# A change to a kernel

A Trainium2 kernel in raw Bass. Each change is traced through the code before it is run; then its result is given, and at the end why.

## The inputs

From the reference program:

~~~python
D_MODEL = 1024
BATCH = 1
SEQ = 256
DEPTH = 2
GRID_W = 64
CTX_LEN = 256
N_MIXERS = 3
MOD_CHUNKS = 6
NORM_EPS = 1e-6
SGU_CHUNK = 128
SGU_WIDTH = 2 * D_MODEL
SGU_GROUPS = 8
SGU_GROUP_DIM = SGU_WIDTH // SGU_GROUPS
POOL_WINDOWS = (2, 4, 8, 16)
POOL_WIDTH = D_MODEL
POOL_GROUPS = len(POOL_WINDOWS)
POOL_GROUP_DIM = POOL_WIDTH // POOL_GROUPS
HEAD_DIM = 128
N_Q_HEADS = D_MODEL // HEAD_DIM
N_KV_HEADS = 2
Q_PER_KV = N_Q_HEADS // N_KV_HEADS
AXIS_DIM = HEAD_DIM // 2
ROPE_THETA = 10000.0
ATTN_BLOCK = 128
PEER_HEADS = 8
PEER_KEYS = 128
PEER_EXPERTS = PEER_KEYS * PEER_KEYS
PEER_TOPK = 16
PEER_QDIM = 256
PEER_HALF = PEER_QDIM // 2
PEER_CHUNK = 128
kernel_name = 'hybrid_diffusion_sgu_pool_gqa_peer'
_drawn_inputs = setup_inputs
def setup_inputs(seed: int = 0) -> dict:
    key = jax.random.key(seed)
    ks = iter(jax.random.split(key, 32))
    def nrm(shape, scale):
        return jax.random.normal(next(ks), shape, jnp.float32) * scale
    d = D_MODEL
    n_sgu = len(range(0, DEPTH, N_MIXERS))
    n_pool = len(range(1, DEPTH, N_MIXERS))
    n_attn = len(range(2, DEPTH, N_MIXERS))
    qkv_w = (N_Q_HEADS + 2 * N_KV_HEADS) * HEAD_DIM
    return {
        'x': nrm((BATCH, SEQ, d), 1.0),
        'c': nrm((BATCH, d), 1.0),
        'ctx': nrm((BATCH, CTX_LEN, d), 1.0),
        'c_ctx': nrm((d,), 1.0),
        'ada_w': nrm((DEPTH, d, MOD_CHUNKS * d), 0.5 * d ** -0.5),
        'ada_b': nrm((DEPTH, MOD_CHUNKS * d), 0.02),
        'norm1_g': 1.0 + nrm((DEPTH, d), 0.05),
        'norm2_g': 1.0 + nrm((DEPTH, d), 0.05),
        'sgu_w_in': nrm((n_sgu, d, 2 * SGU_WIDTH), d ** -0.5),
        'sgu_v_gain': 1.0 + nrm((n_sgu, SGU_WIDTH), 0.05),
        'sgu_w_s': nrm((n_sgu, SGU_GROUPS, SGU_CHUNK, SGU_CHUNK), SGU_CHUNK ** -0.5),
        'sgu_b_s': 1.0 + nrm((n_sgu, SGU_GROUPS, SGU_CHUNK), 0.05),
        'sgu_w_out': nrm((n_sgu, SGU_WIDTH, d), SGU_WIDTH ** -0.5),
        'pool_w_in': nrm((n_pool, d, POOL_WIDTH), d ** -0.5),
        'pool_w_grp': nrm((n_pool, POOL_GROUPS, POOL_GROUP_DIM, POOL_GROUP_DIM), POOL_GROUP_DIM ** -0.5),
        'pool_scale': 1.0 + nrm((n_pool, POOL_WIDTH), 0.05),
        'pool_w_out': nrm((n_pool, POOL_WIDTH, d), POOL_WIDTH ** -0.5),
        'attn_w_qkv': nrm((n_attn, d, qkv_w), d ** -0.5),
        'attn_q_gain': 1.0 + nrm((n_attn, HEAD_DIM), 0.05),
        'attn_k_gain': 1.0 + nrm((n_attn, HEAD_DIM), 0.05),
        'attn_w_o': nrm((n_attn, N_Q_HEADS * HEAD_DIM, d), (N_Q_HEADS * HEAD_DIM) ** -0.5),
        'peer_w_q': nrm((DEPTH, d, PEER_HEADS * PEER_QDIM), d ** -0.5),
        'peer_k1': nrm((DEPTH, PEER_HEADS, PEER_KEYS, PEER_HALF), PEER_HALF ** -0.5),
        'peer_k2': nrm((DEPTH, PEER_HEADS, PEER_KEYS, PEER_HALF), PEER_HALF ** -0.5),
        'peer_u': nrm((DEPTH, PEER_EXPERTS, d), d ** -0.5),
        'peer_v': nrm((DEPTH, PEER_EXPERTS, d), PEER_HEADS ** -0.5),
        'final_gain': 1.0 + nrm((d,), 0.05),
    }
def setup_inputs(seed=0):
    import zlib
    import numpy as np
    out = dict(_drawn_inputs(seed))
    spreads = {}
    factors = {'norm2_g': 2.966, 'sgu_v_gain': 4.01, 'sgu_b_s': 4.168, 'pool_scale': 4.04}
    for name, (base, spread) in spreads.items():
        noise = np.random.default_rng([zlib.crc32(name.encode()), seed]).standard_normal(out[name].shape)
        drawn = base * np.exp(spread * noise) if base else spread * noise
        out[name] = __import__('jax').numpy.asarray(drawn.astype(out[name].dtype))
    for name, factor in factors.items():
        out[name] = (out[name] * factor).astype(out[name].dtype)
    return out
~~~

## The kernel

This version passes the check below. Parts that the changes do not touch are left out, as marked.

~~~python
from contextlib import ExitStack
import concourse.bass as bass
import numpy as np
from concourse import mybir
P = 128
D = 1024
KT = D // P
T = 256
TT = T // P
LAYERS = 2
CHUNKS = 6
EPS = 1e-6
SGU_W = 2048
SGU_FT = SGU_W // P
# ... lines 15 to 22 left out
RAW = 4
BANKS = 4
HALF = 512
BAND = KEYS // 2
# ... lines 27 to 32 left out
BASE = {}
TOTAL = 0
for _name, _layer, _tiles in STREAM:
    BASE[_name, _layer] = TOTAL
    TOTAL += _tiles
def build(nc, xt_d, c_d, ada_d, adab_d, n1_d, n2_d, fg_d, w_in_d, vg_d, ws_d, bs_d, w_out_d, p_in_d, p_grp_d,
# ... lines 39 to 43 left out
    stream_dram = {("w_v", 0): w_in_d[SGU_FT:2 * SGU_FT], ("w_u", 0): w_in_d[0:SGU_FT], ("w_out", 0): w_out_d,
                   ("p_in", 1): p_in_d, ("p_out", 1): p_out_d}
    for layer in range(LAYERS):
# ... lines 47 to 49 left out
    ctx = ExitStack()
    with ctx:
        def sb(name, shape, dt=fp32, at=None):
            return (at or ctx).enter_context(nc.sbuf_tensor(name, shape, dt))
        def sem(name):
            return ctx.enter_context(nc.semaphore(name))
        XT = sb("XT", [P, KT, T])
        with ExitStack() as one:
            raw = [sb(f"raw{s}", [P, KT * P], at=one) for s in range(RAW)]
        wL = [sb(f"wL{s}", [P, KT * P], f32r) for s in range(RAW)]
        wH = [sb(f"wH{s}", [P, KT * P], f32r) for s in range(RAW)]
# ... lines 61 to 64 left out
        hH, hL = hX[:, :, 0, :], hX[:, :, 1, :]
# ... lines 66 to 71 left out
        with ExitStack() as one:
            oneE = sb("oneE", [P, GRP, BAND], fp16, at=one)
            oneA0 = sb("oneA0", [P, GRP, 2, BAND], fp16, at=one)
            selK = sb("selK", [P, 2, T, 2], bf16, at=one)
        with ExitStack() as one:
            iota = sb("iota", [P, KEYS], at=one)
# ... lines 78 to 85 stand in the diff
        adab = sb("adab", [P, LAYERS * CHUNKS * KT])
        n1 = sb("n1", [P, LAYERS * KT])
        n2 = sb("n2", [P, LAYERS * KT])
        fg = sb("fg", [P, KT])
        vg = sb("vg", [P, SGU_FT])
        ps = sb("ps", [P, KT])
        csT = sb("csT", [P, KT])
        gs = sb("gs", [P, 5, KT])
        eps = sb("eps", [P, 1])
        mean_w = sb("mean_w", [P, P])
        ident = sb("ident", [P, P])
# ... lines 97 to 101 left out
        inv = sb("inv", [P, TT])
        cond = sb("cond", [P, D])
        selG = sb("selG", [P, T, 2, 2], fp16)
        with ExitStack() as mix:
            UV = sb("UV", [P, 32, T], at=mix)
# ... lines 107 to 109 left out
            sq = sb("sq", [P, KT, T], at=mix)
# ... lines 111 to 118 left out
        with ExitStack() as ad:
            ada_f = [sb(f"ada_f{x}", [P, D], at=ad) for x in range(16)]
        with ExitStack() as ad:
            sb("under_ada_m", [P, 112 * T], at=ad)
            ada_m = [sb(f"ada_m{x}", [P, D], at=ad) for x in range(4)]
# ... lines 124 to 130 left out
            S = sb("S", [P, TT, 2 * HEADS, KEYS], at=tk)
# ... lines 132 to 141 left out
            zsum = sb("zsum", [P, TT * HEADS], at=tk)
        with ExitStack() as rr:
            R = sb("R", [P, EXP_TILES, T], at=rr)
        with ExitStack() as oo:
# ... lines 146 to 152 stand in the diff
        s_keys = sem("s_keys")
        s_small = sem("s_small")
        s_const = sem("s_const")
        s_silu = sem("s_silu")
# ... lines 157 to 159 left out
        s_hl = sem("s_hl")
        s_sum = sem("s_sum")
        s_query = sem("s_query")
        s_query_sum = sem("s_query_sum")
# ... lines 164 to 170 stand in the diff
        s_l0 = sem("s_l0")
        s_l1 = sem("s_l1")
        s_low = sem("s_low")
        s_low_p = sem("s_low_p")
        s_pe = sem("s_pe")
# ... lines 176 to 182 left out
        s_rstd = sem("s_rstd")
        s_first_l = sem("s_first_l")
        s_xn = sem("s_xn")
        s_hf = sem("s_hf")
        s_hH = sem("s_hH")
        s_hin = sem("s_hin")
# ... lines 189 to 193 left out
        s_sv = sem("s_sv")
# ... lines 195 to 226 left out
        def modcol(layer, chunk, j=0, n=KT):
            at = (layer * CHUNKS + chunk) * KT + j
            return mod[:, at:at + n]
# ... lines 230 to 234 left out
        small_loads = [(n2[:, :], n2_d), (fg[:, :], fg_d), (vg[:, :], vg_d), (ps[:, :], ps_d), (bs[:, :, :], bs_d),
                       (ws[:, :, :], ws_d)]
        BIAS, SMALL = 16 * len(bias_loads), 16 * len(small_loads)
        NORMS = 2 * LAYERS + 1
        ADA_FRONT, ADA_U0, ADA_V0, ADA_U1 = 2 * KT, 5 * KT, 6 * KT, 11 * KT
# ... lines 240 to 247 stand in the diff
        QUERY_NARROW, QUERY_WIDE = 3, 13
        ACT_PER_LAYER = QUERY_NARROW + EXP_TILES
        SEARCH = BAND
        NARROW = 4
# ... lines 252 to 268 left out
        def _(sp):
            def load(src, base, i, s, first=False):
                if not first:
                    sp.wait_ge(s_pe, 4 * i + (base + s - 3))
                tile = src[s] if first else src[ds(4 * i + s, 1)]
                sp.dma_start(raw[s % RAW][:, :], tile).then_inc(s_raw[s % RAW], 16)
            def load_ada(place, m):
                sp.wait_ge(s_acc, m - len(place) + 1)
# ... lines 277 to 313 stand in the diff
                src, base = stream_dram[name, layer], BASE[name, layer]
                done = 0
                if name == "w_q":
                    for s in range(4):
                        load(src, base, 0, s)
                    if layer == 0:
                        sp.wait_ge(s_mixed, SGU_FT)
                    else:
                        sp.wait_ge(s_pooled, PG)
                    sp.wait_ge(s_raw[0], 4 * base + 16)
                    sp.dma_start(spare[:, :], src[4]).then_inc(s_raw[0], 16)
# ... lines 325 to 351 left out
            for p in range(4):
                sp.wait_ge(s_hf, p + 1)
                sp.dma_start(out_d[:, 2 * p:2 * p + 2, :], hf[:, 2 * p:2 * p + 2, :]).then_inc(s_out, 16)
            sp.wait_ge(s_out, 64)
        @block.gpsimd
        def _(pool):
            pool.memset(ident[:, :], 0.0).then_inc(s_const, 1)
            pool.memset(mean_w[:, :], 1.0 / D).then_inc(s_const, 1)
# ... lines 360 to 363 left out
            pool.affine_select(out=ident[:, :], in_=ident[:, :], compare_op=ALU.not_equal, fill=1.0, base=0,
                               pattern=[[-1, P]], channel_multiplier=1).then_inc(s_const, 1)
            def low_second(base, i, s, n=1, place=None):
# ... lines 367 to 372 stand in the diff
                    nc.gpsimd.tensor_tensor(wL[t % RAW][:, at:at + HALF], raw[t % RAW][:, at:at + HALF],
                                            wH[t % RAW][:, at:at + HALF].bitcast(fp32), ALU.subtract).then_inc(s_first_l, 1)
            def low_whole(base, i, s):
                pool.wait_ge(s_h, 4 * i + (base + s + 1))
                nc.gpsimd.tensor_tensor(wL[s % RAW][:, :], raw[s % RAW][:, :], wH[s % RAW][:, :].bitcast(fp32),
                                        ALU.subtract).then_inc(s_low_p, 1)
# ... lines 379 to 393 stand in the diff
                    pool.wait_ge(s_l1, BASE["w_q", 1] - HALVES[1])
                for t in range(16):
                    low_second(BASE["w_q", layer], 0, t, place=spare if t == 4 else None)
                with pool.Fori(0, SEARCH // 4) as i:
                    for s in range(4):
                        low_whole(end, i, s)
                if layer == 0:
                    pool.wait_ge(s_h, BASE["p_in", 1] + 3)
                    pool.wait_ge(s_acc, ADA_U1)
                    pool.dma_start(UV[:, 0:8, :], p_grp_d).then_inc(s_late, 16)
                    pool.wait_ge(s_pe, BASE["v", 0] + 116)
# ... lines 405 to 407 left out
        def _(act):
            def split_high(base, i, s, place=None):
                act.wait_ge(s_raw[s % RAW], 16 * i + (base + s) // 4 * 16 + 16)
                nc.scalar.activation(wH[s % RAW][:, :], (place or raw[s % RAW])[:, :], ACT.Copy).then_inc(s_h, 1)
            def ahead(base, i, s):
                split_high(base, i, s + 3)
# ... lines 414 to 419 left out
            def high_h(n, k):
                act.wait_ge(s_xn, KT * n + k + 1)
                nc.scalar.activation(hH[:, k, :], sq[:, k, :], ACT.Identity,
                                     bias=modcol(n // 2, 3 * (n % 2), k, 1)).then_inc(s_hH, 1)
# ... lines 424 to 430 left out
            def gated_high(f, count):
                act.wait_ge(s_gf, count)
                nc.scalar.activation(gH[:, f, :], UV[:, SGU_FT + f, :], ACT.Copy).then_inc(s_gH, 1)
# ... lines 434 to 437 left out
            for dst, src in bias_loads:
                act.dma_start(dst, src).then_inc(s_bias, 16)
            act.wait_ge(s_first, 16)
            nc.scalar.activation(csT[:, :], csT[:, :], ACT.Silu).then_inc(s_silu, 1)
            act.wait_ge(s_const, 5)
# ... lines 443 to 473 stand in the diff
                    def tokens_squared(g):
                        for c in range(TT):
                            act.wait_ge(s_bank_a, 4 + 4 * g + 2 * c + 2)
# ... lines 477 to 491 stand in the diff
                            tokens_squared(3)
                            act.wait_ge(s_ssq, 1)
                            nc.scalar.activation(vstd[:, :], ssum[:, :], ACT.Sqrt, bias=eps[:, :], scale=1.0 / SGU_W)\
                                .then_inc(s_vstd, 1)
                        ahead(W_U, t // 4, t % 4)
                        act.wait_ge(s_pe, W_U + t + 1)
                        nc.scalar.activation(UV[:, t, :], ring[t % 4][:, 0:T], ACT.Gelu).then_inc(s_bank_a, 1)
                        for f in HIGH_AT.get(t, ()):
                            gated_high(f, f + 1)
                    gated_high(14, 15)
# ... lines 502 to 507 stand in the diff
                                ahead(W_OUT, j // 2, 2 * (j % 2) + kk)
                            if j == 0 and kk:
                                warm_root()
# ... lines 511 to 515 left out
                else:
# ... lines 517 to 522 left out
                    def tile_out(j):
                        act.wait_ge(s_pe, base + j + 1)
# ... lines 525 to 639 left out
                last = BAND // 4 - 1
# ... lines 641 to 657 left out
                last = BAND // 4 - 1
# ... lines 659 to 676 left out
                for tt in range(TT):
                    nc.scalar.activation(otok[:, tt, 0:512], O[2 * tt][:, :], ACT.Copy).then_inc(s_oc_a, 1)
                act.wait_ge(s_pe, base + EXP_TILES)
                nc.scalar.activation(otok[:, 1, 512:1024], O[3][:, :], ACT.Copy).then_inc(s_oc_a, 1)
# ... lines 681 to 685 left out
        def _(dve):
            steps = [0]
            def step(ins):
                steps[0] += 1
                ins.then_inc(s_vstep, 1)
                return steps[0]
# ... lines 692 to 700 stand in the diff
                                        ALU.subtract).then_inc(s_l0, 4)
            def low_tile(base, i, s):
                dve.wait_ge(s_h, 4 * i + (base + s + 1))
                nc.vector.tensor_tensor(wL[s % RAW][:, :], raw[s % RAW][:, :], wH[s % RAW][:, :].bitcast(fp32),
                                        ALU.subtract).then_inc(s_low, 1)
            def ahead(base, i, s):
                low_first(base, i, s + 2)
            def ahead_whole(base, i, s):
                low_tile(base, i, s + 2)
# ... lines 710 to 721 stand in the diff
                last = step(nc.vector.tensor_tensor(mod[:, lo:hi], mod[:, lo:hi], adab[:, lo:hi], ALU.add))
                after(last)
                if unit is not None:
                    last = step(nc.vector.tensor_scalar(mod[:, lo:hi], mod[:, lo:hi], unit, None, ALU.mult))
                for m in norms:
                    gain = (n1, n2)[m % 2]
                    last = step(nc.vector.scalar_tensor_tensor(gs[:, m, :], modcol(m // 2, 3 * (m % 2) + 1), 1.0,
                                                               gain[:, m // 2 * KT:m // 2 * KT + KT], ALU.add, ALU.mult))
                after(last)
            def inverse_root(n):
                dve.wait_ge(s_std, TT * (n + 1))
                nc.vector.reciprocal(inv[:, :], std[:, :]).then_inc(s_inv, 1)
            def scaled(n, k):
                nc.vector.scalar_tensor_tensor(sq[:, k, :], XT[:, k, :], gs[:, n, k:k + 1], O[2][:, 0:T], ALU.mult,
                                               ALU.mult).then_inc(s_xn, 1)
            def low_h(n, k):
                dve.wait_ge(s_hH, KT * n + k + 1)
                nc.vector.scalar_tensor_tensor(hL[:, k, :], sq[:, k, :], modcol(n // 2, 3 * (n % 2), k, 1),
                                               hH[:, k, :].bitcast(fp32), ALU.add, ALU.subtract).then_inc(s_hin, 1)
            def norm(n):
                inverse_root(n)
                dve.wait_ge(s_rstd, n + 1)
                if n == NORMS - 1:
                    for k in range(KT):
                        ins = nc.vector.scalar_tensor_tensor(hf[:, k, :], XT[:, k, :], fg[:, k:k + 1], O[2][:, 0:T], ALU.mult,
# ... lines 747 to 765 left out
            def window_ready(g):
                def ends(row):
                    return row.rearrange("p (b e) -> p b e", e=PAD)[:, 0:T // PAD:T // PAD - 1, :]
                place, hi_t, lo_t = window(0), ends(window(1)), ends(window(2))
# ... lines 770 to 776 left out
                after(step(nc.vector.tensor_scalar(lo_t, ends(place), -half, 0.0, ALU.add, ALU.max)))
                after(step(nc.vector.tensor_tensor(hi_t, hi_t, lo_t, ALU.subtract)))
                step(nc.vector.reciprocal(ends(window(3 + g)), hi_t))
            nc.vector.memset(tick[:, 1:2], 0.0).then_inc(s_bank_v, 4)
            nc.vector.memset(tick[:, 2:3], 0.0).then_inc(s_bank_a, 4)
# ... lines 782 to 810 stand in the diff
                if layer == 0:
                    m = ADA_FRONT
                    def gate_tile(f):
                        dve.wait_ge(s_mixed, f + 1)
                        g = f // (SGU_FT // SGU_G)
                        nc.vector.scalar_tensor_tensor(
                            hf[:, f % 8, :].rearrange("p (c t) -> p c t", c=TT),
                            O[f % 4][:, 0:T].rearrange("p (c t) -> p c t", c=TT), vg[:, f:f + 1],
                            bs[:, g:g + 1, :].to_broadcast([P, TT, P]), ALU.mult, ALU.add).then_inc(s_sv, 1)
                    def gate_by(f):
                        dve.wait_ge(s_sv, f + 1)
                        dve.wait_ge(s_bank_a, 4 + SGU_FT + f + 1)
                        nc.vector.tensor_tensor(UV[:, SGU_FT + f, :], hf[:, f % 8, :], UV[:, f, :], ALU.mult)\
                            .then_inc(s_gf, 1)
                    def gated_low(f):
                        dve.wait_ge(s_gH, f + 1)
# ... lines 827 to 834 stand in the diff
                            dve.wait_ge(s_vc, 8)
                            nc.vector.tensor_reduce(ssum[:, :], ssq[:, :].rearrange("p (c f) -> p c f", c=TT), AX.X,
                                                    ALU.add).then_inc(s_ssq, 1)
                        if t == 1:
                            dve.wait_ge(s_small, SMALL)
                            dve.wait_ge(s_vstd, 1)
                            after(step(nc.vector.reciprocal(ssum[:, :], vstd[:, :])))
                            for c in range(TT):
                                nc.vector.tensor_scalar(wsn[:, c, :], ws[:, :, :].rearrange("p g t -> p (g t)"),
                                                        ssum[:, c:c + 1], None, ALU.mult).then_inc(s_vn, 1)
# ... lines 845 to 852 left out
                        for f in LOW_AT.get(t, ()):
                            gated_low(f)
                    gate_by(14)
# ... lines 856 to 870 stand in the diff
                        dve.wait_ge(s_pe, W_OUT + 4 * (j // 2) + 3 + j % 2)
                        residual(0, 2, j, ring[j % 4]).then_inc(s_bank_v, 1)
                else:
# ... lines 874 to 879 left out
                    def pooled_low(n):
                        dve.wait_ge(s_gH, SGU_FT + n + 1)
                        f = POOL_ORDER[n]
                        nc.vector.scalar_tensor_tensor(gL[:, n, :], pool_bank(n)[:, 0:T], ps[:, f:f + 1],
                                                       gH[:, n, :].bitcast(fp32), ALU.mult, ALU.subtract).then_inc(s_gL, 1)
# ... lines 885 to 1180 left out
                dve.wait_ge(s_pe, base + EXP_TILES)
                nc.vector.tensor_copy(otok[:, 0, 512:1024], O[1][:, :]).then_inc(s_oc_v, 1)
                for j in range(KT):
                    if j % 2 == 0:
                        dve.wait_ge(s_ot, layer * 4 + j // 2 + 1)
                    residual(layer, 5, j, ring[j // 2], j % 2).then_inc(s_res, 1)
# ... lines 1187 to 1190 left out
        def _(pe):
            mm = nc.tensor.matmul
            def tile_product(base, i, s, bank, xH, xL, k0=0, first=True, last=True, pairs=None, whole=None, by_pool=None):
                if whole is not None:
                    pe.wait_ge(s_low, 4 * i + (base - WHOLE[whole] + s + 1))
# ... lines 1196 to 1202 stand in the diff
                    a, b = wH[s % RAW][:, k * P:k * P + P], wL[s % RAW][:, k * P:k * P + P]
                    mm(bank[:, 0:T], a, xH[:, k0 + k, :], start=(first and k == 0), stop=False)
                    mm(bank[:, 0:T], a, xL[:, k0 + k, :], start=False, stop=False)
                    ins = mm(bank[:, 0:T], b, xH[:, k0 + k, :], start=False, stop=(last and k == KT - 1))
                ins.then_inc(s_pe, 1)
            def first_tiles(base, n, emptied, before, count):
                def high(t, k):
                    mm(ring[t][:, 0:T], wH[t][:, k * P:k * P + P], hH[:, k, :], start=(k == 0), stop=False)
                    mm(ring[t][:, 0:T], wL[t][:, k * P:k * P + P], hH[:, k, :], start=False, stop=False)
                def low(t, k):
                    ins = mm(ring[t][:, 0:T], wH[t][:, k * P:k * P + P], hL[:, k, :], start=False, stop=(k == KT - 1))
                    if k == KT - 1:
                        ins.then_inc(s_pe, 1)
                def weights(half, tiles):
                    pe.wait_ge((s_l0, s_l1)[half], base - HALVES[base >= BASE["p_in", 1]] + tiles)
                for t in range(count):
                    pe.wait_ge(emptied, before + t + 1)
                for k in range(KT):
# ... lines 1221 to 1230 left out
                    pe.wait_ge(s_hin, KT * n + k + 1)
                    for t in range(2):
                        low(t, k)
                if count > 2:
                    weights(1, 3)
                    for k in range(4, KT):
                        high(2, k)
                        low(2, k)
            def gate_block(g, s, kk):
# ... lines 1240 to 1250 stand in the diff
                    mm(gate_bank(g, tt)[:, :], a, low, start=False, stop=False)
                if g == 0:
                    pe.wait_ge(s_hin, k + 1)
                for tt in range(TT):
                    ins = mm(gate_bank(g, tt)[:, :], hL[:, k, tt * P:tt * P + P], high, start=False, stop=(k == KT - 1))
                if kk:
                    ins.then_inc(s_pe, 1)
            def stage(name, layer, emptied, before, lo=0, hi=None, **made):
                base = BASE[name, layer]
                tiles = {n: t for n, l, t in STREAM}[name]
                with pe.Fori(lo // 4, (tiles if hi is None else hi) // 4) as i:
                    for s in range(4):
                        pe.wait_ge(emptied, 4 * i + (before + s + 1))
                        tile_product(base, i, s, ring[s], hH, hL, **made)
            def mean(n, j):
                pe.wait_ge(s_sq, KT * n + j + 1)
                for tt in range(TT):
# ... lines 1268 to 1277 stand in the diff
                for _ in range(n):
                    mm((ring[3] if bank is None else bank)[:, 0:P], mean_w[:, :], ident[:, :], start=True, stop=True)
            def mix_tile(f):
                if f == 0:
                    pe.wait_ge(s_vn, TT)
                if f >= 4:
                    pe.wait_ge(s_sv, f - 3)
                for c in range(TT):
                    ins = mm(O[f % 4][:, c * P:c * P + P], vtok[:, c, f * P:f * P + P],
                             wsn[:, c, f // (SGU_FT // SGU_G) * P:f // (SGU_FT // SGU_G) * P + P], start=True, stop=True)
                ins.then_inc(s_mixed, 1)
            def group_product(n):
# ... lines 1290 to 1296 left out
                for kk in range(2):
                    at, k = (2 * f + kk) * P, f // 2 * 2 + kk
                    ins = mm(pool_bank(n)[:, 0:T], wg[:, at:at + P], vtok[:, 0, k * T:k * T + T],
                             start=(kk == 0), stop=(kk == 1))
                ins.then_inc(s_pg, 1)
            def scores(layer, j):
# ... lines 1303 to 1309 left out
                for tt in range(TT):
                    ins = mm(score_bank(b, tt)[:, j % 4 * P:j % 4 * P + P], UV[:, j, tt * P:tt * P + P],
                             keys[:, j % 2, j // 2, :], start=True, stop=True)
                    if j % 4 == 3:
                        ins.then_inc(s_sc, 1)
# ... lines 1315 to 1321 stand in the diff
            keep_clock(6)
# ... lines 1323 to 1337 stand in the diff
                        for f in MIX_AT.get(t, ()):
                            mix_tile(f)
                    for t in range(2 * KT):
                        i, s = t // 4, t % 4
                        j, kk = 2 * i + s % 2, s // 2
# ... lines 1343 to 1350 left out
                        if t == 13:
                            pe.wait_ge(s_sv, SGU_FT)
                else:
# ... lines 1354 to 1356 left out
                    def out_blocks(j, lo, hi):
                        for k in range(lo, hi):
# ... lines 1359 to 1365 left out
                            ins = mm(ring[j % 4][:, 0:T], b, gH[:, k, :], start=False, stop=(k == KT - 1))
# ... lines 1367 to 1389 left out
                    for j in range(2, KT):
                        pe.wait_ge(s_bank_v, 2 * KT + j + 1)
                        tile_product(BASE["p_out", 1], j // 4, j % 4, ring[j % 4], gH, gL)
                        mean(3, j - 2)
                if layer == 0:
# ... lines 1395 to 1400 stand in the diff
                spread(n)
                keep_clock(5)
                before = ACT_EVACS + ACT_PER_LAYER * layer + QUERY_NARROW
# ... lines 1404 to 1408 left out
                def query_product(i, s):
                    base, bank = BASE["w_q", layer], ring[s]
                    for k in range(KT):
                        if k % 4 == 0:
                            pe.wait_ge((s_l0, s_l1)[k // 4], base - HALVES[layer] + 4 * i + s + 1)
                        mm(bank[:, :], wH[s][:, k * P:k * P + P], hX[:, k, :, :].rearrange("p two t -> p (two t)"),
                           start=(k == 0), stop=False)
                        ins = mm(bank[:, 0:T], wL[s][:, k * P:k * P + P], hH[:, k, :], start=False, stop=(k == KT - 1))
                    ins.then_inc(s_pe, 1)
                first_tiles(BASE["w_q", layer], n, s_bank_a, before - QUERY_NARROW, QUERY_NARROW)
# ... lines 1419 to 1426 left out
                def grids(i, x, band):
                    pe.wait_ge(s_one, 2 * i + ((2 * layer + band) * NGRP + x + 1))
                    for t in range(GRP):
                        grid = (O, ring)[band][x][:, t * BAND:(t + 1) * BAND]
                        for part in range(2):
                            ins = mm(grid, oneB[x][:, t, :], oneA[x][:, t, part, :], start=(part == 0), stop=(part == 1))
                    ins.then_inc(s_grid, 1)
                def wide_product(base, i, s, bank, lows, made):
                    pe.wait_ge(lows, 4 * i + (base - made + s + 1))
                    for k in range(KT):
                        mm(bank[:, :], wH[s][:, k * P:k * P + P], hX[:, k, :, :].rearrange("p two t -> p (two t)"),
                           start=(k == 0), stop=False)
                        ins = mm(bank[:, 0:T], wL[s][:, k * P:k * P + P], hH[:, k, :], start=False, stop=(k == KT - 1))
# ... lines 1440 to 1451 left out
                for a in range(3):
                    for tt in range(TT):
                        ins = nc.tensor.transpose(O[a][:, tt * P:tt * P + P], sel[:, a, tt, :], ident[:, :])
# ... lines 1455 to 1473 left out
                def values(i, s, first=False, last=False):
                    pe.wait_ge(s_gL2, 4 * i + (layer * EXP_TILES + s + 1))
                    pe.wait_ge(s_low, 4 * i + (base - WHOLE[layer] + s + 1))
                    for half in range(2):
                        high = wH[s][:, half * HALF:half * HALF + HALF]
                        low = wL[s][:, half * HALF:half * HALF + HALF]
                        for tt in range(TT):
# ... lines 1481 to 1485 left out
                            ins = mm(o[:, :], b, high, start=False, stop=last)
# ... lines 1487 to 1508 left out
                for j in range(KT):
# ... lines 1510 to 1514 left out
                    for tt in range(TT):
                        ins = nc.tensor.transpose(ring[j // 2][:, (j % 2) * T + tt * P:(j % 2) * T + tt * P + P],
                                                  otok[:, tt, j * P:j * P + P], ident[:, :])
                    if j % 2:
                        ins.then_inc(s_ot, 1)
# ... lines 1520 to 1526 left out
def tiles_of(w, n_in):
    n = w.shape[-1]
    w = w.reshape(n_in, KT, P, n // P, P).transpose(3, 0, 2, 1, 4)
    return np.ascontiguousarray(w.reshape(n // P * n_in, P, KT * P))
def kernel(**inputs):
    import concourse.bacc as bacc
    from concourse.bass_utils import run_bass_kernel_spmd
# ... lines 1534 to 1540 stand in the diff
        "ada": np.ascontiguousarray(a["ada_w"].reshape(LAYERS, D, CHUNKS, KT, P).transpose(0, 2, 3, 4, 1)
                                    .reshape(LAYERS * CHUNKS * KT, P, D)),
        "adab": cols(a["ada_b"]),
        "n1": cols(a["norm1_g"]),
# ... lines 1545 to 1557 left out
        "w_q": np.stack([tiles_of(a["peer_w_q"][i], 1) for i in range(LAYERS)]),
# ... lines 1559 to 1571 left out
~~~

## The check

Each version is built for the chip and then run in the instruction-level simulator with its race detector on. The run must end, and the outputs must be finite and agree with the reference within bounds. A version can fail by a data race, a semaphore race, a deadlock, NaN or inf, wrong values, a read of memory that it has not written, or a refusal by the build. The simulator fills memory that was never written with NaN and refuses most reads of bytes that still belong to an earlier tile. The race detector takes semaphore waits and drains, with what follows from them, as order. Queue order serves between TensorE's matmuls and transposes, except in the row-tile case below; on another engine it does not order a compute instruction's write after an earlier compute instruction's read, whatever the distance. It also counts as data races, when nothing orders them, two engines on one PSUM bank and 32-partition quadrant, reads included; two matmuls from different row tiles of one tiling mode into one bank and quadrant; and two Pool instructions in which different Q7 cores both read or both write the same 16 partitions, the cores being counted from each operand's start partition. A wait on an engine's compute instruction covers its earlier compute instructions. Most reads of SBUF or PSUM bytes last written under another tensor's name are refused, padding included.

## Change 1, to the kernel above

~~~diff
--- before.py
+++ after.py
@@ -78,8 +78,6 @@
         shared = sb("shared", [P, 5 * T])
         with ExitStack() as one:
             gate_rest = sb("gate_rest", [P, T], at=one)
-        with ExitStack() as one:
-            rows = sb("rows", [P, T], at=one)
         oneA = [oneA0, sb("oneA1", [P, GRP, 2, BAND], fp16)]
         iota_b = sb("iota_b", [P, KEYS], bf16)
         mod = sb("mod", [P, LAYERS * CHUNKS * KT])
@@ -146,7 +144,9 @@
             sb("under_otok", [P, 88 * T], at=oo)
             otok = sb("otok", [P, TT, D], at=oo)
         ring = [ctx.enter_context(nc.psum_tensor(f"ring{b}", [P, 512], fp32)) for b in range(BANKS)]
-        O = [ctx.enter_context(nc.psum_tensor(f"O{b}", [P, 512], fp32)) for b in range(4)]
+        O = [ctx.enter_context(nc.psum_tensor(f"O{b}", [P, 512], fp32)) for b in range(2)]
+        O23 = ctx.enter_context(nc.psum_tensor("O23", [P, D], fp32))
+        O += [O23[:, 0:HALF], O23[:, HALF:]]
         s_first = sem("s_first")
         s_bias = sem("s_bias")
         s_x = sem("s_x")
@@ -164,7 +164,7 @@
         s_acc = sem("s_acc")
         s_row = sem("s_row")
         s_cond = sem("s_cond")
-        s_rows = sem("s_rows")
+        s_filled = sem("s_filled")
         s_shift = sem("s_shift")
         s_raw = [sem(f"s_raw{x}") for x in range(RAW)]
         s_h = sem("s_h")
@@ -240,8 +240,9 @@
         ADA_U = (ADA_U0, ADA_U1)
         ADA_END = 12 * KT
         ADA_SLOTS = tuple(s for s in range(12) if s % 3 < 2)
-        ADA_TILES = 12
-        FRONT_P = (0, 1, 3)
+        OUT_ADA = (1, 1, 1, 1, 2, 1, 2, 1, 1, 1, 1, 1, 1, 1, 0, 0)
+        BLOCK_GROUPS = 3
+        BLOCK_TILES = 4 * BLOCK_GROUPS
         V_LO, V_HI = BAND, 124
         W_V, W_U, W_OUT = BASE["w_v", 0], BASE["w_u", 0], BASE["w_out", 0]
         ACT_EVACS = 32
@@ -277,37 +278,41 @@
                 sp.dma_start(place[m % len(place)][:, :], ada_d[m]).then_inc(s_ada[m % 4], 16)
             def load_front(n):
                 sp.dma_start(ada_f[n][:, :], ada_d[n // 2 + (KT, 0)[n % 2]]).then_inc(s_front[n], 16)
+            def load_gate(t):
+                load(stream_dram["w_v", 0], 0, t // 4, t % 4, first=(t < 4))
             def load_ada_v(x, k):
                 sp.wait_ge(s_acc, KT * x + (ADA_V0 + k - 3))
                 sp.dma_start(ada_v[k % 4][:, :], ada_d[ds(KT * x + (ADA_V0 + k), 1)]).then_inc(s_ada[k % 4], 16)
             sp.dma_start(csT[:, :], c_d).then_inc(s_first, 16)
             sp.dma_start(XT[:, :, :], xt_d).then_inc(s_x, 16)
             for g in range(4):
-                for n in range(4):
-                    if (g, n) == (0, 0):
-                        load(stream_dram["w_v", 0], 0, 0, 0, first=True)
-                    load_front(4 * g + n)
-                    if g and n == 1:
-                        load(stream_dram["w_v", 0], 0, g, 0)
-                        load(stream_dram["w_v", 0], 0, g, 1)
-                    if g == 0 and n == 1:
-                        load(stream_dram["w_v", 0], 0, 0, 1, first=True)
-                for t in (2, 3):
-                    load(stream_dram["w_v", 0], 0, g, t, first=(g == 0))
+                if g == 0:
+                    load(stream_dram["w_v", 0], 0, 0, 0, first=True)
+                load_front(4 * g)
+                load_front(4 * g + 1)
+                if g == 0:
+                    load(stream_dram["w_v", 0], 0, 0, 1, first=True)
+                else:
+                    load_gate(3 * g)
+                    load_gate(3 * g + 1)
+                load_front(4 * g + 2)
+                load_front(4 * g + 3)
+                load_gate(3 * g + 2)
+            for t in range(BLOCK_TILES, 16):
+                load_gate(t)
+            for dst, src in small_loads:
+                sp.dma_start(dst, src).then_inc(s_small, 16)
             m = ADA_FRONT
             for t in range(16):
                 load(stream_dram["w_u", 0], W_U, t // 4, t % 4)
-                if t == 0:
-                    for dst, src in small_loads:
-                        sp.dma_start(dst, src).then_inc(s_small, 16)
-                if t < ADA_TILES:
+                if t < 8 or t > 11:
                     load_ada(ada_m, m)
                     m += 1
             sp.dma_start(keys[:, 0], k1_d[0]).then_inc(s_keys, 16)
             sp.dma_start(keys[:, 1], k2_d[0]).then_inc(s_keys, 16)
             for t in range(16):
                 load(stream_dram["w_out", 0], W_OUT, t // 4, t % 4)
-                if t < ADA_TILES:
+                if 2 < t < 15:
                     load_ada(ada_m, m)
                     m += 1
             for name, layer, tiles in STREAM[3:]:
@@ -367,6 +372,9 @@
                 pool.wait_ge(s_h, 4 * i + (base + s + 1))
                 nc.gpsimd.tensor_tensor(wL[s % RAW][:, HALF:], (place or raw[s % RAW])[:, HALF:],
                                         wH[s % RAW][:, HALF:].bitcast(fp32), ALU.subtract).then_inc(s_l1, n)
+            def low_out(i, s, n=1):
+                pool.wait_ge(s_h, 4 * i + (W_OUT + s + 1))
+                nc.gpsimd.tensor_tensor(wL[s][:, :], raw[s][:, :], wH[s][:, :].bitcast(fp32), ALU.subtract).then_inc(s_l1, n)
             def front_low(t):
                 pool.wait_ge(s_h, t + 1)
                 for at in (0, HALF):
@@ -379,15 +387,14 @@
             for layer in range(LAYERS):
                 base, end = (0, BASE["p_in", 1])[layer], BASE["u", layer]
                 if layer == 0:
-                    for g in range(4):
-                        for s in FRONT_P:
-                            front_low(4 * g + s)
-                    low_second(W_U, 0, 0, W_U + 1)
+                    for t in range(BLOCK_TILES):
+                        front_low(t)
+                    low_out(0, 0, W_OUT + 1)
                     for s in range(1, 4):
-                        low_second(W_U, 0, s)
-                    with pool.Fori(W_U // 4 + 1, (BASE["w_q", 0] - base) // 4) as i:
+                        low_out(0, s)
+                    with pool.Fori(1, 4) as i:
                         for s in range(4):
-                            low_second(base, i, s)
+                            low_out(i, s)
                 else:
                     for s in range(4):
                         low_second(base, 0, s)
@@ -443,31 +450,28 @@
             warm_root()
             for x in range(2):
                 act.wait_ge(s_row, x + 1)
-                nc.scalar.activation(cond[:, x * HALF:x * HALF + HALF], ring[x][:, :], ACT.Copy).then_inc(s_cond, 1)
+                nc.scalar.activation(cond[:, x * HALF:x * HALF + HALF], O[2 + x][:, :], ACT.Copy).then_inc(s_cond, 1)
             act.wait_ge(s_x, 16)
             for j in range(KT):
                 square(j)
             root(0)
             split_high(W_V, 0, 0)
-            act.wait_ge(s_rstd, 1)
-            nc.scalar.activation(rows[:, :], O[2][:, 0:T], ACT.Copy).then_inc(s_rows, 1)
             def front_h(k):
-                act.wait_ge(s_shift, k + 1)
-                high_h(0, k)
+                act.wait_ge(s_xn, k + 1)
+                nc.scalar.activation(hH[:, k, :], sq[:, k, :], ACT.Copy).then_inc(s_hH, 1)
             for g in range(4):
                 front_h(2 * g)
                 if g:
-                    split_high(W_V, g, 0)
-                split_high(W_V, g, 1)
+                    split_high(W_V, 0, 3 * g)
+                split_high(W_V, 0, 3 * g + 1)
                 front_h(2 * g + 1)
-                split_high(W_V, g, 2)
-                split_high(W_V, g, 3)
+                split_high(W_V, 0, 3 * g + 2)
                 if g == 2:
                     warm()
             for layer in range(LAYERS):
                 if layer == 0:
                     def tokens_out(g):
-                        act.wait_ge(s_pe, W_V + 12 + g + 1)
+                        act.wait_ge(s_pe, (10, 11, 12, 16)[g])
                         for c in range(TT):
                             nc.scalar.activation(vtok[:, c, g * HALF:g * HALF + HALF], gate_bank(g, c)[:, :], ACT.Gelu)\
                                 .then_inc(s_bank_a, 2)
@@ -477,15 +481,16 @@
                             nc.scalar.activation((sq, hf)[c][:, 2 * g:2 * g + 2, :].rearrange("p a b -> p (a b)"),
                                                  vtok[:, c, g * HALF:g * HALF + HALF], ACT.Square,
                                                  accum_out=ssq[:, 4 * c + g:4 * c + g + 1]).then_inc(s_vc, 1)
+                    split_high(W_V, 3, 0)
                     tokens_out(0)
-                    split_high(W_U, 0, 0)
-                    tokens_squared(0)
+                    split_high(W_V, 3, 1)
                     tokens_out(1)
-                    split_high(W_U, 0, 1)
-                    tokens_squared(1)
+                    split_high(W_V, 3, 2)
                     tokens_out(2)
-                    split_high(W_U, 0, 2)
-                    tokens_squared(2)
+                    split_high(W_V, 3, 3)
+                    for g in range(3):
+                        tokens_squared(g)
+                        split_high(W_U, 0, g)
                     tokens_out(3)
                     for t in range(16):
                         if t == 0:
@@ -502,6 +507,9 @@
                     ahead(W_OUT, 0, 0)
                     gated_high(15, 16)
                     act.wait_ge(s_small, SMALL)
+                    act.wait_ge(s_sv, SGU_FT)
+                    for x in range(2):
+                        nc.scalar.activation(O[2 + x][:, :], cond[:, x * HALF:x * HALF + HALF], ACT.Copy).then_inc(s_filled, 1)
                     for j in range(KT):
                         for kk in range(2):
                             if 0 < 2 * j + kk < 15:
@@ -692,9 +700,13 @@
             def after(n):
                 dve.wait_ge(s_vstep, n)
             def low_first(base, i, s, n=1, place=None):
+                width = D if base < W_OUT and base + 4 * i + s < W_OUT else HALF
                 dve.wait_ge(s_h, 4 * i + (base + s + 1))
-                nc.vector.tensor_tensor(wL[s % RAW][:, 0:HALF], (place or raw[s % RAW])[:, 0:HALF],
-                                        wH[s % RAW][:, 0:HALF].bitcast(fp32), ALU.subtract).then_inc(s_l0, n)
+                nc.vector.tensor_tensor(wL[s % RAW][:, 0:width], (place or raw[s % RAW])[:, 0:width],
+                                        wH[s % RAW][:, 0:width].bitcast(fp32), ALU.subtract).then_inc(s_l0, n)
+            def front_rest(k):
+                dve.wait_ge(s_hH, k + 1)
+                nc.vector.tensor_tensor(hL[:, k, :], sq[:, k, :], hH[:, k, :].bitcast(fp32), ALU.subtract).then_inc(s_hin, 1)
             def front_low(t):
                 dve.wait_ge(s_h, t + 1)
                 nc.vector.tensor_tensor(wL[t % RAW][:, :], raw[t % RAW][:, :], wH[t % RAW][:, :].bitcast(fp32),
@@ -710,12 +722,16 @@
             def add_ada(tile, at):
                 nc.vector.scalar_tensor_tensor(tile[:, :], tile[:, :], 1.0, cond[:, :], ALU.mult, ALU.mult,
                                                accum_out=mod[:, at:at + 1]).then_inc(s_acc, 1)
+            def add_ada_psum(tile, at):
+                both = O23[:, :]
+                nc.vector.scalar_tensor_tensor(tile[:, :], tile[:, :], 1.0, both, ALU.mult, ALU.mult,
+                                               accum_out=mod[:, at:at + 1]).then_inc(s_acc, 1)
             def ada_front(n):
                 dve.wait_ge(s_front[n], 16)
-                add_ada(ada_f[n], n // 2 + (KT, 0)[n % 2])
-            def ada_tile(place, m):
+                add_ada_psum(ada_f[n], n // 2 + (KT, 0)[n % 2])
+            def ada_tile(place, m, psum=False):
                 dve.wait_ge(s_ada[m % 4], 16 * ((m - ADA_FRONT) // 4 + 1))
-                add_ada(place[m % len(place)], m)
+                (add_ada_psum if psum else add_ada)(place[m % len(place)], m)
             def modulations(lo_chunk, hi_chunk, norms, unit=None):
                 lo, hi = lo_chunk * KT, hi_chunk * KT
                 dve.wait_ge(s_acc, hi)
@@ -782,29 +798,29 @@
             dve.wait_ge(s_bias, BIAS)
             after(step(nc.vector.tensor_scalar(adab[:, KT:2 * KT], adab[:, KT:2 * KT], 1.0, None, ALU.add)))
             dve.wait_ge(s_cond, 2)
-            dve.wait_ge(s_x, 16)
             for k in range(KT):
                 ada_front(2 * k)
                 if k == 0:
                     inverse_root(0)
                 else:
-                    low_h(0, k - 1)
-                    if k % 2 == 0:
-                        front_low(2 * k - 2)
+                    front_rest(k - 1)
                 dve.wait_ge(s_acc, 2 * k + 1)
-                scale = step(nc.vector.scalar_tensor_tensor(gs[:, 0, k:k + 1], modcol(0, 1, k, 1), adab[:, KT + k:KT + k + 1],
-                                                            n1[:, k:k + 1], ALU.add, ALU.mult))
+                step(nc.vector.scalar_tensor_tensor(gs[:, 0, k:k + 1], modcol(0, 1, k, 1), adab[:, KT + k:KT + k + 1],
+                                                    n1[:, k:k + 1], ALU.add, ALU.mult))
                 ada_front(2 * k + 1)
                 if k == 0:
-                    dve.wait_ge(s_rows, 1)
-                after(scale)
-                nc.vector.scalar_tensor_tensor(sq[:, k, :], XT[:, k, :], gs[:, 0, k:k + 1], rows[:, :], ALU.mult,
-                                               ALU.mult).then_inc(s_xn, 1)
+                    dve.wait_ge(s_x, 16)
+                    dve.wait_ge(s_rstd, 1)
+                    for j in range(KT):
+                        last = step(nc.vector.tensor_tensor(sq[:, j, :], XT[:, j, :], ring[3][:, 0:T], ALU.mult))
+                    after(last)
                 dve.wait_ge(s_acc, 2 * k + 2)
-                nc.vector.tensor_tensor(modcol(0, 0, k, 1), modcol(0, 0, k, 1), adab[:, k:k + 1], ALU.add)\
-                    .then_inc(s_shift, 1)
-            low_h(0, KT - 1)
-            front_low(14)
+                after(step(nc.vector.tensor_tensor(modcol(0, 0, k, 1), modcol(0, 0, k, 1), adab[:, k:k + 1], ALU.add)))
+                nc.vector.tensor_scalar(sq[:, k, :], sq[:, k, :], gs[:, 0, k:k + 1], modcol(0, 0, k, 1), ALU.mult, ALU.add)\
+                    .then_inc(s_xn, 1)
+            front_rest(KT - 1)
+            for t in range(BLOCK_TILES, 16):
+                front_low(t)
             low_first(W_U, 0, 0)
             low_first(W_U, 0, 1)
             for layer in range(LAYERS):
@@ -827,8 +843,9 @@
                         nc.vector.tensor_tensor(gL[:, f, :], UV[:, SGU_FT + f, :], gH[:, f, :].bitcast(fp32),
                                                 ALU.subtract).then_inc(s_gL, 1)
                     for t in range(16):
-                        ahead(W_U, t // 4, t % 4)
-                        if t < ADA_TILES:
+                        if t < 14:
+                            ahead(W_U, t // 4, t % 4)
+                        if t < 8:
                             ada_tile(ada_m, m)
                             m += 1
                         if t == 0:
@@ -856,15 +873,15 @@
                     gated_low(12)
                     gate_by(15)
                     gated_low(13)
-                    ahead(W_OUT, 0, 0)
                     gated_low(14)
                     gated_low(15)
+                    dve.wait_ge(s_filled, 2)
                     for j in range(KT):
                         for s in range(2):
-                            if j or s:
-                                ahead(W_OUT, j // 2, 2 * (j % 2) + s)
-                            if 2 * j + s < ADA_TILES:
-                                ada_tile(ada_m, m)
+                            if j == KT - 1:
+                                low_first(BASE["w_q", 0], 0, s, 17 if s == 0 else 1)
+                            for _ in range(OUT_ADA[2 * j + s]):
+                                ada_tile(ada_m, m, psum=True)
                                 m += 1
                         if j == KT - 1:
                             modulations(3, 5, (1,))
@@ -1196,7 +1213,9 @@
                 if by_pool is not None:
                     pe.wait_ge(s_low_p, 4 * i + (base - BY_POOL[by_pool] + s + 1))
                 for k in range(KT):
-                    if whole is None and by_pool is None and k % 4 == 0:
+                    if base == W_OUT and k == 0:
+                        pe.wait_ge(s_l1, 4 * i + (base + s + 1))
+                    elif whole is None and by_pool is None and base != W_OUT and k % 4 == 0 and (k == 0 or base > W_OUT):
                         pe.wait_ge((s_l0, s_l1)[k // 4], 4 * i + (base - HALVES[base >= BASE["p_in", 1]] + s + 1))
                     if pairs and k % 2 == 0:
                         pe.wait_ge(pairs[0], pairs[1] + pairs[2] * (k // 2 + 1))
@@ -1240,11 +1259,13 @@
                 k = 2 * s + kk
                 if g == 0:
                     pe.wait_ge(s_hH, k + 1)
-                if g in FRONT_P:
-                    pe.wait_ge(s_first_l, 2 * (len(FRONT_P) * s + FRONT_P.index(g)) + kk + 1)
+                n = BLOCK_GROUPS * s + g if g < BLOCK_GROUPS else BLOCK_TILES + s
+                if g < BLOCK_GROUPS:
+                    pe.wait_ge(s_first_l, 2 * n + kk + 1)
                 elif kk == 0:
                     pe.wait_ge(s_l0, 4 * s + 4)
-                high, low = wH[g][:, kk * HALF:kk * HALF + HALF], wL[g][:, kk * HALF:kk * HALF + HALF]
+                high = wH[n % RAW][:, kk * HALF:kk * HALF + HALF]
+                low = wL[n % RAW][:, kk * HALF:kk * HALF + HALF]
                 for tt in range(TT):
                     a = hH[:, k, tt * P:tt * P + P]
                     mm(gate_bank(g, tt)[:, :], a, high, start=(k == 0), stop=False)
@@ -1268,10 +1289,10 @@
                     ins = mm(O[tt][:, 0:P], sq[:, j, tt * P:tt * P + P], mean_w[:, :], start=(j == 0), stop=(j == KT - 1))
                     if j == KT - 1:
                         ins.then_inc(s_ms, 1)
-            def spread(n):
+            def spread(n, bank=None):
                 pe.wait_ge(s_inv, n + 1)
                 for tt in range(TT):
-                    ins = mm(O[2][:, tt * P:tt * P + P], inv[:, tt:tt + 1].to_broadcast([P, P]), ident[:, :],
+                    ins = mm((O[2] if bank is None else bank)[:, tt * P:tt * P + P], inv[:, tt:tt + 1].to_broadcast([P, P]), ident[:, :],
                              start=True, stop=True)
                 ins.then_inc(s_rstd, 1)
             def keep_clock(n, bank=None):
@@ -1315,7 +1336,7 @@
             pe.wait_ge(s_const, 5)
             pe.wait_ge(s_silu, 1)
             for k in range(KT):
-                ins = mm(ring[k // 4][:, k % 4 * P:k % 4 * P + P], csT[:, k:k + 1].to_broadcast([P, P]), ident[:, :],
+                ins = mm(O[2 + k // 4][:, k % 4 * P:k % 4 * P + P], csT[:, k:k + 1].to_broadcast([P, P]), ident[:, :],
                          start=True, stop=True)
                 if k % 4 == 3:
                     ins.then_inc(s_row, 1)
@@ -1323,15 +1344,24 @@
             for j in range(KT):
                 mean(0, j)
             keep_clock(6)
-            spread(0)
-            keep_clock(6)
-            pe.wait_ge(s_cond, 2)
-            pe.wait_ge(s_rows, 1)
+            spread(0, ring[3])
+            keep_clock(8, ring[2])
             for layer in range(LAYERS):
                 if layer == 0:
                     for s in range(4):
-                        for g, kk in ((0, 0), (1, 0), (0, 1), (1, 1), (2, 0), (2, 1), (3, 0), (3, 1)):
-                            gate_block(g, s, kk)
+                        gate_block(0, s, 0)
+                        if s == 0:
+                            pe.wait_ge(s_xn, 1)
+                        gate_block(1, s, 0)
+                        gate_block(0, s, 1)
+                        gate_block(1, s, 1)
+                        gate_block(2, s, 0)
+                        gate_block(2, s, 1)
+                    pe.wait_ge(s_acc, ADA_FRONT)
+                    pe.wait_ge(s_cond, 2)
+                    for s in range(4):
+                        gate_block(3, s, 0)
+                        gate_block(3, s, 1)
                     for t in range(16):
                         pe.wait_ge(s_bank_a, (6, 8, 10, 12)[t] if t < 4 else 16 + t + 1)
                         tile_product(W_U, t // 4, t % 4, ring[t % 4], hH, hL)
@@ -1395,6 +1425,8 @@
                     pe.wait_ge(s_keys, 32)
                 n = 2 * layer + 1
                 mean(n, KT - 2)
+                if layer == 0:
+                    pe.wait_ge(s_acc, ADA_U0)
                 keep_clock(4, O[3])
                 mean(n, KT - 1)
                 keep_clock(4, O[3])
@@ -1534,7 +1566,8 @@
     a = {k: np.asarray(v) for k, v in inputs.items()}
     def cols(w):
         return np.ascontiguousarray(w.reshape(-1, P).T)
-    w_gate = a["sgu_w_in"][0][:, SGU_W:].reshape(4, 2, P, 4, HALF).transpose(0, 3, 2, 1, 4).reshape(SGU_FT, P, KT * P)
+    w_gate = a["sgu_w_in"][0][:, SGU_W:].reshape(4, 2, P, 4, HALF).transpose(0, 3, 2, 1, 4)
+    w_gate = np.concatenate([w_gate[:, 0:3].reshape(12, P, KT * P), w_gate[:, 3].reshape(4, P, KT * P)])
     arrays = {
         "xt": np.ascontiguousarray(a["x"][0].reshape(T, KT, P).transpose(2, 1, 0)),
         "c": cols(a["c"]),
~~~

### Trace

1. The hunks in order.
- `rows` leaves SBUF.
- `O[2]` and `O[3]` become halves of `O23`, [P, 1024] fp32.
- `s_rows` becomes `s_filled`. Constants `OUT_ADA`, `BLOCK_GROUPS = 3` and `BLOCK_TILES = 12` arrive.
- SP: gate tiles reordered, `small_loads` earlier, ada loads at w_u t<8 or t>11 and w_out 2<t<15.
- Pool: `low_out` on `s_l1`, front lows for tiles 0..11.
- ACT: cond comes from `O[2+x]`, `front_h` is a Copy, tokens_out waits are (10, 11, 12, 16), and cond is written back into `O[2+x]`.
- DVE: full-width lows below W_OUT, `front_rest`, `add_ada_psum`, a new front loop.
- PE: new `tile_product` waits, `gate_block` indices, `spread` bank, block order, and an `s_acc` wait before `keep_clock(4, O[3])`.
- Host: `w_gate` order.

2. PSUM space and legality. ring takes 4 banks, O0/O1 take 2 and O23 takes 4 KiB, so all 8 banks are used. Each half is one bank, so no matmul crosses a bank. `add_ada_psum` has one SBUF and one PSUM input. The Trainium skill (PSUM page) permits one PSUM tensor input per VectorE instruction, and its advanced-details page says one instruction may read several banks. The ACT fill writes fp32. Legal. Slices of `O[2]` remain ordinary slices of an AP.

3. Which banks hold the groups? `gate_bank` is left out, but the PE waits (6, 8, 10, 12) for ring[0..3], against `s_bank_a` = 4+4g+2c+2, match g0 = ring0/1 and g1 = ring2/3. Groups 2 and 3 then take O, and the new `s_acc` wait before g3 fits O2/O3.

4. Does anything collide in the front? PE writes cond to O2/O3, ACT copies it, and DVE waits `s_cond` 2 before reading O23. The means go to O0/O1. `spread(0, ring[3])` is read by eight DVE multiplies. Meanwhile PE writes ring[2] by keep_clock, then ring0/1 by g0. `pe.wait_ge(s_xn, 1)` precedes g1, and `s_xn` 1 comes after those multiplies. g2 writes O0/O1, which ACT read before `s_std`, and hence before `s_inv` 1, on which spread waited. g3 waits `s_acc` 16 and `s_cond` 2, so both readers of O23 are finished. No collision.

5. Front values. DVE writes sq = XT*rstd after `s_x` and `s_rstd`. The latter also covers the mean's reads of sq. At k=0 `after(last)` closes the first read. For each k, `after(step(shift))` covers both gs and the shift column before the in-place tensor_scalar. hH is its rounding and hL = sq − hH. The same formula as scale*x*rstd + shift results.

6. Tile numbering. The host gives 3s+g for g<3 and 12+s for g3; PE uses the same `n`, slot `n % RAW`. ACT splits 0, 1, 2, then 3, 4, 5, 6, 7, 8, 9, 10, 11, then 12..15, so `s_h` = t+1. `s_pe` rises 3 per s: at s=3 it reaches 10, 11, 12 for g0, g1, g2, then 13..16. These are the tokens_out counts. Loading tile t waits t−3, so tile t−4 has been consumed.

7. Can the front deadlock? SP blocks at gate 4 on `s_pe` 1 before fronts 6 and 7. Block (0,0,1) needs `s_hin` 2. `front_rest(1)` runs at k=2 after `ada_front(4)`, whose load is issued before gate 3. Middle: gate 7 waits `s_pe` 4, hence hin 4 at DVE k=4 with front 8, already issued. Gate 10 waits 7, hence hin 6 with front 12, already issued. Last: gate 13 waits 10, hence hin 8, after the DVE loop. ACT: split 4 precedes front_h(3) but needs only hH 2; split 7 needs hH 4 and comes after front_h(3); split 10 needs hH 6 and comes after front_h(5). It moves on every trip.

8. Low counts. Pool raises `s_first_l` by two for each of 12 tiles, and PE waits 2n+kk+1. DVE tiles 12..15 give `s_l0` 4, 8, 12, 16. W_U lows (two ahead, then t<14 giving 2..15) bring it to 32, all full width. The first w_q low adds 17, giving 49, which is base 48 + 1. Pool's `low_out(0,0,33)` takes `s_l1` to 33 and its last to 48, and w_q continues at 49. PE waits 33+t on `s_l1` for W_OUT. Both streams match. The HALVES values are left out; layer 0's offset of 0 fits these totals.

9. Are raw or wL overwritten early when producers change? Pool writing wL[0] for w_out tile 0 follows `s_h` 33, which follows the load that waited `s_pe` 29, past PE's read of DVE's wL[0]. In the other direction, w_q tile 0 waits through `s_pe` 45. Closed.

10. Early reuse of memory. `tokens_out(0)` writes vtok after `s_pe` 10. That required hH 8, `s_xn` 8, all sixteen ada_front reads, and hin 8, so the last sq read is done before `tokens_squared` rewrites sq. `small_loads` are issued after gate 15 waited `s_pe` 12, the same coverage. `rows` was a closed stack, so oneA1 keeps its start.

11. ada counts. w_u consumes 8 (m 16..23). OUT_ADA sums to 16, ending at 40 = ADA_U0. Loads: 12 + 12 = 24, also ending at 40. `load_ada` waits m−3. m=24 waits 21. m=28, at w_out t=3, waits 25, reached by OUT_ADA[0] after `s_filled`. Middle: iteration 6 consumes 31 and 32; m=32, at t=7, waits 29, already reached in iteration 4, and `s_pe` W_OUT+4. Last: m=39 at t=14 waits 36 and W_OUT+11, both before iteration 13. No cycle.

12. The fill. ACT waits `s_sv` 16, so every mix bank has been read, and DVE waits `s_filled` 2 before reading O23. DVE needs nothing from ACT's later loop before that, and ACT's fill needs only the gates done earlier. PE's later writes to O3 and O2 follow `s_acc` 40. Mean writes O0/O1 only. PE lines 1343 to 1350 are left out, so their banks cannot be checked; `keep_clock` defaults to ring[3]. `modulations(3, 5)` waits `s_acc` 40, already met.

13. No fault was found, so the forecast is a pass. The riskiest new access is DVE's long read of O23 during w_out. It is closed by `s_filled` in front and `pe.wait_ge(s_acc, ADA_U0)` behind. The front's ring[3] read is closed by `pe.wait_ge(s_xn, 1)`. What remains is the unseen PE lines.

Verdict before the run: it passes the check (chance of passing: 83 in 100).

### Result

The version passed the check. It also gave the right result on a Trainium2 chip.

## Why change 1 passed

A near version failed with a data race:

~~~text
PsumBankConflict: PSUM bank conflict (core 0): DVE READ(O23) and the earlier Activation READ(O23) both use PSUM bank 6, partitions 0-31, and nothing orders them: the earlier instruction is Activation instruction #5 and engine DVE is only synchronized with Activation instructions through #3.
Prior Instruction I-1360 : ACT Activation wait:S[s_row]>=1 out=[dt.float32@cond_set:[[1024, 128], [1, 512]]] in=[dt.float32@O23_set:[[1024, 128], [1, 512]], 0, 1, 0] func=ActivationFunctionType.Copy  update:S[s_cond]++1
[cut]
~~~

From that version to this one:

~~~diff
--- before.py
+++ after.py
@@ -313,5 +313,5 @@
             for t in range(16):
                 load(stream_dram["w_out", 0], W_OUT, t // 4, t % 4)
-                if t < 12:
+                if 2 < t < 15:
                     load_ada(ada_m, m)
                     m += 1
@@ -798,5 +798,5 @@
             dve.wait_ge(s_bias, BIAS)
             after(step(nc.vector.tensor_scalar(adab[:, KT:2 * KT], adab[:, KT:2 * KT], 1.0, None, ALU.add)))
-            dve.wait_ge(s_row, 2)
+            dve.wait_ge(s_cond, 2)
             for k in range(KT):
                 ada_front(2 * k)
~~~

The place where the change could most easily have broken is the start of `ada_front`. The condition row now lies in PSUM. ACT copies each half with `nc.scalar.activation(cond[...], O[2 + x][:, :], ACT.Copy).then_inc(s_cond, 1)`, and DVE reads both halves through `O23[:, :]` in `add_ada_psum`. Neither engine writes O23 there, but the rule given with the check counts two engines on one bank and quadrant, reads included. The Trainium skill (PSUM page) reports the same for ScalarE and VectorE reads on trn2: a hardware error and mostly wrong data.

`dve.wait_ge(s_cond, 2)` keeps it right, because both increments come from the ACT copies. The near version waited `s_row` 2 there. PE raises that after writing the two halves, so it orders DVE after PE's writes and not after the ACT copies. Its message names the pair: DVE READ(O23) against the Activation READ(O23) that waits `s_row` and updates `s_cond`, in bank 6.

At the other uses, `pe.wait_ge(s_acc, ADA_FRONT)` and `pe.wait_ge(s_cond, 2)` hold group 3 off O2 and O3. `dve.wait_ge(s_filled, 2)` puts the w_out reads after ACT's refill, and `pe.wait_ge(s_acc, ADA_U0)` puts PE's next use after those reads.

The trace in hindsight. Step 4 decided it: "DVE waits `s_cond` 2 before reading O23" is the line that the near run lacked. Step 13 ranks the later w_out read as riskier, yet step 4 had already closed the front.

One clause of step 12 is false: it says that ACT's fill needs only the gates done earlier. The verdict does not depend on it.

ACT's refill also comes after `ahead(W_OUT, 0, 0)`, which splits w_out tile 3. SP issues that tile before the first ada load of that loop, m = 28, which waits `s_acc` 25, so no cycle forms. The near version's other differing line, `if t < 12:`, put that ada load at t = 0, in front of tile 3. By the code that closes a cycle through `s_filled`, a second fault that the race message does not report.

Step 3 infers the group banks from waits, because `gate_bank` is left out. Step 8 takes HALVES from fitting totals, and step 12 could not see all PE lines. The pass shows no fault from these in the simulator; the chip run gave the right result.

To carry over. When a VectorE operand moves into PSUM beside an existing ScalarE read of the same bank, check that VectorE's waits put it after the ScalarE read, as the read's own semaphore does, and not only after the matmul that wrote the bank, since two reads also collide.
